# A change to a kernel

A Trainium2 kernel in raw Bass. Each change is traced through the code before it is run; then its result is given, and at the end why.

## The inputs

From the reference program:

~~~python
D_MODEL = 1024
BATCH = 1
SEQ = 256
DEPTH = 1
DEC_BATCH = 8
DEC_SEQ = 16
PAST_LEN = 256
CHUNK = 64
Q_BLOCK = 128
N_MEM = 256
H_MLA = 8
Q_LORA = 256
KV_LORA = 128
NOPE_DIM = 64
ROPE_DIM = 32
V_DIM = 64
ROPE_THETA = 10000.0
MLA_SCALE = (NOPE_DIM + ROPE_DIM) ** -0.5
H_FOX = 8
HD_FOX = 64
FOX_SCALE = HD_FOX ** -0.5
FORGET_BIAS_INIT = 3.0
H_MEM = 4
HD_MEM = 128
MEM_SCALE = HD_MEM ** -0.5
N_BRANCH = 3
N_EXPERTS = 64
TOP_K = 8
N_GROUPS = 8
TOPK_GROUPS = 4
D_EXPERT = 256
D_SHARED = 256
ROUTED_SCALE = 2.5
ALPHA = (2 * DEPTH) ** 0.25
BETA = (8 * DEPTH) ** -0.25
NORM_EPS = 1e-5
NEG_INF = -1e30
IN_WIDTHS = (Q_LORA, KV_LORA, ROPE_DIM, H_FOX * HD_FOX, H_FOX * HD_FOX, H_FOX * HD_FOX, H_FOX,
             H_MEM * HD_MEM, N_BRANCH * D_MODEL)
D_IN = sum(IN_WIDTHS)
kernel_name = "hybrid_mla_fox_memory_moe_stream_step"
~~~

The reference program's inputs, by name, type and shape:

~~~text
x_prompt: float32 [1, 256, 1024]
x_sample: float32 [8, 16, 1024]
mem_prompt: float32 [1, 256, 1024]
cache_mla_latent: float32 [1, 8, 256, 128]
cache_mla_krope: float32 [1, 8, 256, 32]
cache_fox_k: float32 [1, 8, 256, 8, 64]
cache_fox_v: float32 [1, 8, 256, 8, 64]
cache_fox_logf: float32 [1, 8, 256, 8]
cache_mem_k: float32 [1, 8, 256, 4, 128]
cache_mem_v: float32 [1, 8, 256, 4, 128]
ln1_g: float32 [1, 1024]
ln1_b: float32 [1, 1024]
w_in: float32 [1, 1024, 5544]
b_f: float32 [1, 8]
q_norm_g: float32 [1, 256]
w_q_up: float32 [1, 256, 768]
kv_norm_g: float32 [1, 128]
w_kv_up: float32 [1, 128, 1024]
w_mem_k: float32 [1, 1024, 512]
w_mem_v: float32 [1, 1024, 512]
w_br_mla: float32 [1, 512, 1024]
w_br_fox: float32 [1, 512, 1024]
w_br_mem: float32 [1, 512, 1024]
w_out: float32 [1, 1024, 1024]
ln2_g: float32 [1, 1024]
ln2_b: float32 [1, 1024]
w_router: float32 [1, 1024, 64]
router_bias: float32 [1, 64]
w_e_gate: float32 [1, 64, 1024, 256]
w_e_up: float32 [1, 64, 1024, 256]
w_e_down: float32 [1, 64, 256, 1024]
w_s_gate: float32 [1, 1024, 256]
w_s_up: float32 [1, 1024, 256]
w_s_down: float32 [1, 256, 1024]
~~~

## The kernel

This version passes the check below. Parts that the changes do not touch are left out, as marked.

~~~python
from contextlib import ExitStack
import numpy as np
import concourse.bass as bass
from concourse import mybir
F32 = mybir.dt.float32
I32 = mybir.dt.int32
ALU = mybir.AluOpType
ACT = mybir.ActivationFunctionType
AX = mybir.AxisListType.X
P = 128
D = 1024
KD = D // P
SEQ, NB, NQ, PAST, NMEM = 256, 8, 16, 256, 256
TT = 3
T = TT * P
H, HM = 8, 4
QL, KVL, RD, ND = 256, 128, 32, 64
CHUNK = 64
E, TOPK, NG, TG = 64, 8, 8, 4
FE = 256
CAP = 64
PAIRS = E // 2
CHUNK_CAP = 32
MORE = 92
FIXED = PAIRS + 1
LAST = PAIRS + MORE // 4
EARLY = PAIRS // 2 - 2
COLS = E + MORE + 16
# ... lines 29 to 76 left out
    half = RD // 2
    inv = np.float32(10000.0) ** (-np.arange(half, dtype=np.float32) / np.float32(half))
    pos = np.concatenate([np.arange(SEQ), PAST + np.arange(P) % NQ]).astype(np.float32)
# ... lines 80 to 127 left out
def plan():
# ... lines 129 to 137 left out
        for half in range(2):
# ... lines 139 to 204 left out
        for half in range(2):
            s.append(("T", "y", j, half))
    for j in range(TT):
# ... lines 208 to 231 stand in the diff
    U = units()
    PLAN = plan()
    WU = w_units()
    NW = 4
    pos_in = {}
    count = {"P": 0, "S": 0, "T": 0, "V": 0}
    for st in PLAN:
        if st[0] in count:
            pos_in[st] = count[st[0]]
            count[st[0]] += 1
    def done_at(*st):
        return pos_in[st] + 1
# ... lines 244 to 258 left out
    first_of = {"lat": 0, "fk": 2, "fv": 4, "fq": 6, "mq": 8, "mk": 10, "mv": 12, "g": 14, "br": 26, "out": 32, "s_gate": 36, "s_up": 37, "s_down": 38}
    with ExitStack() as ctx:
        def region(name, cols):
            return ctx.enter_context(nc.sbuf_tensor(name, [P, cols], F32))
        def sem(name):
            return ctx.enter_context(nc.semaphore(name))
# ... lines 265 to 267 left out
            def take(self, *shape):
                n = int(np.prod(shape))
                v = self.reg[:, self.at:self.at + n]
                self.at += n
                assert self.at <= self.cols, (self.at, self.cols)
                if len(shape) == 2:
                    v = v.rearrange("p (a b) -> p a b", b=shape[1])
                if len(shape) == 3:
                    v = v.rearrange("p (a b c) -> p a b c", b=shape[1], c=shape[2])
                return v
# ... lines 278 to 281 left out
        xT = region("xT", 3072)[:, :].rearrange("p (k t) -> p k t", k=KD)
        R_O = region("branch_out", o_cols)
        R_Y = region("merge", y_cols)
        R_W = region("weight_ring", w_cols)
        R_A = region("arena", a_cols)
        R_M = region("small", m_cols)
        idx = ctx.enter_context(nc.sbuf_tensor("idx", [P, 8], I32))
        table = ctx.enter_context(nc.sbuf_tensor("table", [1, 96], I32))
        def cc(name, rows=P):
            o, w = CST[name]
            return cst[0:rows, o:o + w]
# ... lines 293 to 345 left out
        M = Space(R_M, m_cols)
# ... lines 347 to 354 left out
        rt = M.take(3, 128)
# ... lines 356 to 373 left out
        N = Space(R_Y, y_cols)
        w_rt = N.take(KD, E)
        rb_b = N.take(E)
        sc, sel, masked, rep, mask, tmp3 = (N.take(TT, E) for _ in range(6))
        g8 = N.take(24, 8)
        gs, gm = N.take(24), N.take(24)
        TGP = R_W[:, 6144:6144 + TT * COLS * 3].rearrange("p (j x) -> p j x", j=TT)
        tgp = TGP.rearrange("p j (e c) -> p j e c", c=3)
        t8 = N.take(TT, TOPK)
        wsum = N.take(TT)
        counts, chunks, first, more_n = (N.take(1) for _ in range(4))
        over = N.take(10)
        offs = N.take(MORE)
        since, is_in, begun, shift = (N.take(MORE) for _ in range(4))
        pcol = [N.take(TT, 12) for _ in range(2)]
        info = N.take(LAST + 4, 2)
        now_info = N.take(2, 2)
        fresh = N.take(2)
        empty = N.take(1)
        XO = Space(R_O, o_cols)
        onehot = [XO.take(TT, 2, CAP) for _ in range(2)]
        after_onehot = XO.at
        xgT = [XO.take(KD, P) for _ in range(2)]
# ... lines 397 to 399 left out
        back = [XO.take(T) for _ in range(2)]
        xg = [R_M[:, mark_fr:mark_fr + D], R_W[:, 2 * D:3 * D]]
        yo = [R_W[:, i * D:(i + 1) * D] for i in range(2)]
# ... lines 403 to 408 stand in the diff
        ew_down = [v[:, 4096:6144].rearrange("p (m n) -> p m n", m=2) for v in ew]
        sh_gate, sh_upw = (R_W[:, i * 2048:(i + 1) * 2048].rearrange("p (k f) -> p k f", k=KD) for i in range(2))
# ... lines 411 to 413 left out
        ps = {r: [ctx.enter_context(nc.psum_tensor(f"ps_{r}{i}", [P, 512], F32)) for i in range(2)] for r in "PSTV"}
        done = {r: sem(f"{r}_done") for r in "PSTV"}
        free = {r: sem(f"{r}_free") for r in "PSTV"}
# ... lines 417 to 448 left out
        router_loaded = sem("router_loaded")
# ... lines 450 to 455 left out
        mask_ready = sem("mask_ready")
        count_ready = sem("count_ready")
        flag_ready = sem("flag_ready")
# ... lines 459 to 463 left out
        slots_done = sem("slots_done")
        idx_ready = sem("idx_ready")
        info_ready = sem("info_ready")
        back_ready = sem("back_ready")
# ... lines 468 to 470 left out
        xg_cleared = sem("xg_cleared")
# ... lines 472 to 480 left out
        yo_ready = sem("yo_ready")
        summed = sem("summed")
        added = sem("added")
        gathers_started = sem("gathers_started")
        now_copied = sem("now_copied")
# ... lines 486 to 491 stand in the diff
        last_added = sem("last_added")
        more_step = sem("more_step")
# ... lines 494 to 502 left out
        def if_more(eng):
            eng.wait_ge(flag_ready, 1)
# ... lines 505 to 508 left out
        tiles = [ps["V"][0], ps["V"][1], ps["S"][1]]
        block = ctx.enter_context(nc.Block())
        def w_load(eng, n):
            name, k0, c0, w = WU[n] if len(WU[n]) == 4 else WU[n] + (0, 0, 0)
            if n >= NW:
                ring = last_use[n - NW][0]
                eng.wait_ge(done[ring], done_at(*last_use[n - NW]))
# ... lines 516 to 526 left out
        def _(sp):
# ... lines 528 to 627 left out
            sp.wait_ge(flag_ready, 1)
# ... lines 629 to 647 left out
        def _(pool):
# ... lines 649 to 653 left out
            pool.wait_ge(free["P"], done_at("P", "fk", 2))
            store_pair(pool, "fox_k", fk_tok)
            pool.wait_ge(free["P"], done_at("P", "fv", 2))
            store_pair(pool, "fox_v", fv_tok)
            pool.wait_ge(free["P"], done_at("P", "mk", 1))
            pool.dma_start(flat_out("p_mem_k", 2), mk_tok).then_inc(stored, 16)
# ... lines 660 to 671 stand in the diff
                if not isinstance(n, int) or n >= 2:
                    pool.wait_ge(xg_turned, 2 * n - 2)
# ... lines 674 to 681 stand in the diff
            for n in range(2 * EARLY + 3, FIXED):
                gather(n, n % 2)
            pool.wait_ge(xg_loaded[0], 16 * (FIXED // 2 + 1))
            pool.wait_ge(xg_loaded[1], 16 * (FIXED // 2))
            with if_more(pool):
                for n in range(FIXED, FIXED + 3):
                    gather(n, n % 2)
# ... lines 689 to 694 left out
        def _(pe):
            mm = nc.tensor.matmul
            def bank(st):
                n = pos_in[st]
                if n >= 2:
                    pe.wait_ge(free[st[0]], n - 1)
                return ps[st[0]][n % 2]
            def w_wait(n):
                s = n % NW
                per = [32 if WU[m][0] == "lat" else 16 for m in range(n + 1) if m % NW == s]
                pe.wait_ge(w_loaded[s], sum(per))
                return wring[:, s]
# ... lines 707 to 791 left out
            def gate_products(n, k0):
                st = ("P", "g", n)
                out = bank(st) if k0 == 0 else ps["P"][pos_in[st] % 2]
                slot = w_wait(first_of["g"] + (n // TT) * 2 + k0 // 4)
                j = n % TT
                for k in (k0, k0 + 1):
                    last = mm(out[:, :], xT[:, k, j * P:(j + 1) * P], slot[:, k % 4, :], start=(k == 0), stop=(k == KD - 1))
                if k0 == KD - 2:
                    last.then_inc(done["P"], 1)
            def slot_tokens(n, par, quad=False):
                w = 12 if quad else 6
                pe.wait_ge(onehot_built, n + 1)
                for j in range(TT):
# ... lines 805 to 821 stand in the diff
                if ring == "T":
                    if key[0] == "x":
                        _, j, half = key
                        pe.wait_ge(x_loaded[j], 16)
                        out = bank(st)
# ... lines 827 to 909 left out
                elif ring == "P":
                    if key[0] == "lat":
                        pe.wait_ge(free["T"], done_at("T", "x", key[1], 1))
# ... lines 913 to 915 left out
                    elif key[0] in ("mk", "mv"):
                        pe.wait_ge(free["T"], done_at("T", "mem", 1, 1))
# ... lines 918 to 920 left out
                    elif key[0] == "qr":
                        j = key[1]
                        pe.wait_ge(free["T"], done_at("T", "lat", j))
                        pe.wait_ge(up_loaded, 32)
                        out = bank(st)
                        for k in range(2):
                            wv = w_q[:, k, :].rearrange("p (h c) -> p h c", h=H)[:, :, ND:ND + RD]
# ... lines 928 to 935 left out
                    elif key[0] == "qa":
                        h = key[1]
                        pe.wait_ge(free["P"], done_at("P", "qn", h))
                        pe.wait_ge(free["T"], done_at("T", "uk", 1))
                        out = bank(st)
                        mm(out[:, 0:T], wukT[0:64, h, :], qn_up[0:64, h % 2, :], start=True, stop=True).then_inc(done["P"], 1)
# ... lines 942 to 955 stand in the diff
                    n = key[0]
# ... lines 957 to 964 stand in the diff
                elif ring == "V":
                    if key[0] == "c":
                        out = bank(st)
                        if key[1] == "p":
                            pe.wait_ge(cst_loaded, 16)
                            pe.wait_ge(logf_ready, 1)
                            mm(out[0:40, 0:256], LFn[:, 0, :], cst[:, CST["tri"][0]:CST["tri"][0] + 256], start=True, stop=False)
                            last = mm(out[0:40, P:256], LFn[:, 1, :], cc("tri"), start=False, stop=True)
# ... lines 973 to 981 left out
                    elif key[0] == "ov":
                        kind, g, i, q, rows, keys = U[key[1]]
                        pe.wait_ge(free["V"], done_at("V", "o", key[1]))
# ... lines 985 to 994 left out
                    elif key[0] == "b":
                        _, br, cb, j = key
                        pe.wait_ge(free["T"], done_at("T", "o", len(U) - 1))
                        slot = w_wait(first_of["br"] + br * 2 + cb)
# ... lines 999 to 1002 left out
                    elif key[0] == "out":
                        _, j, half = key
                        pe.wait_ge(free["T"], done_at("T", "y", j, 1))
                        out = bank(st)
                        for k in range(KD):
                            if k % 4 == 0:
# ... lines 1009 to 1029 stand in the diff
                        w_wait(first_of["s_down"])
                        out = bank(st)
                        for m in range(2):
# ... lines 1033 to 1035 left out
            def turn(n, q, count):
                pe.wait_ge(xg_loaded[q], 16 * count)
# ... lines 1038 to 1042 left out
                        last = nc.tensor.transpose(ps["T"][half][:, k * P:(k + 1) * P], xv[:, half * 4 + k, :], ident)
                    last.then_inc(xg_turned, 1)
            def step(n, q, loaded, quad=False, turned=None, listed=False, lists=None):
                pe.wait_ge(xgT_ready, 2 * n + 2)
                for sems, w, bank, finished in ((gate_loaded, ew_gate, ps["P"][0], gate_done), (up_loaded2, ew_up, ps["P"][1], up_done)):
# ... lines 1048 to 1056 left out
                pe.wait_ge(idx_ready, n + 3 if lists is None else lists)
                for m in range(2):
                    last = nc.tensor.transpose(ps["S"][0][:, m * P:(m + 1) * P], hid.rearrange("c (f m) -> c m f", m=2)[:, m, :], ident)
                last.then_inc(hid_turned, 1)
                pe.wait_ge(yo_ready, 2 * n + 2)
                pe.wait_ge(back_ready, n + 1)
# ... lines 1063 to 1072 left out
                for half in range(2):
                    pe.wait_ge(added, 6 * n + 10 + half)
                    for m in range(2):
                        for r, wide, h in strips(q, quad):
# ... lines 1077 to 1086 stand in the diff
            for n in range(2 * EARLY, PAIRS):
                step(n, n % 2, [(n % 2, 32 * (n // 2 + 1))], turned=(n + 1) // 2 + 1, listed=n + 3 < FIXED, lists=min(n + 3, FIXED))
            step(PAIRS, 0, [(0, 32 * (PAIRS // 2 + 1)), (1, 32 * (PAIRS // 2 + 1))], quad=True, lists=FIXED)
            with if_more(pe):
                for n in range(FIXED, FIXED + 2):
                    slot_tokens(n, n % 2, True)
# ... lines 1093 to 1105 left out
        def _(act):
            chain = [0]
            def link(ins):
                chain[0] += 1
                ins.then_inc(act_step, 1)
                act.wait_ge(act_step, chain[0])
# ... lines 1112 to 1118 left out
            fn = nc.scalar.activation
# ... lines 1120 to 1122 left out
            for st in PLAN:
                ring, key = st[0], st[1:]
                if ring == "P":
# ... lines 1126 to 1166 left out
                    last.then_inc(free["P"], 1)
# ... lines 1168 to 1172 left out
                elif ring == "V" and key[0] == "b":
                    n = (key[1] * 2 + key[2]) * TT + key[3]
                    if n == 0:
                        store_gates()
                        act.wait_ge(gates_stored, 16 * 6 * TT)
                        act.wait_ge(free["V"], done_at("V", "o", len(U) - 1))
                        for m in range(2):
                            act.dma_start(egate[m], gates_dram[m]).then_inc(gates_loaded[m], 16)
                    if n + 2 < 6 * TT:
                        act.wait_ge(free["V"], done_at(*st))
                        act.dma_start(egate[n % 2], gates_dram[n + 2]).then_inc(gates_loaded[n % 2], 16)
                elif ring == "rms":
# ... lines 1185 to 1187 left out
                    fn(rst[:, :], rst[:, :], ACT.Exp, scale=-0.5).then_inc(rstd_ready, 1)
                    act.wait_ge(nz_ready, 1)
                    link(fn(lft[:, 2, :], lft[:, 1, :], ACT.Exp))
                    fn(lft[:, 3, :], lft[:, 2, :], ACT.Ln, bias=one).then_inc(lse_ready, 1)
                elif ring == "S":
                    n = key[0]
                    rows, nk = unit_stage(n)
                    act.wait_ge(max_ready, n + 1)
                    if n >= 3:
                        act.wait_ge(done["T"], done_at("T", "p", n - 3))
# ... lines 1198 to 1209 stand in the diff
                act.wait_ge(gate_done, n + 1)
                fn(sil, ps["P"][0][:, 0:256], ACT.Silu).then_inc(silu_ready, 1)
                act.wait_ge(back_ready, n + 2)
                for half in range(2):
                    act.wait_ge(down_done, 2 * n + half + 1)
                    fn(yo[q][:, half * 512:(half + 1) * 512], ps["V"][half][:, :], ACT.Copy, scale=now_info[:, q, 1:2])\
                        .then_inc(yo_ready, 1)
# ... lines 1217 to 1221 left out
            act.wait_ge(yo_ready, 2 * FIXED + 2)
            with if_more(act):
# ... lines 1224 to 1226 left out
                act.wait_ge(yo_ready, 2 * LAST + 2)
            act.sem_inc(pairs_over, 1)
            for j in range(TT):
                act.wait_ge(lnv_ready, TT + j + 1)
                link(fn(rst[:, j:j + 1], rt[:, 0, 2 * j + 1:2 * j + 2], ACT.Ln, bias=eps))
                fn(rst[:, j:j + 1], rst[:, j:j + 1], ACT.Exp, scale=-0.5).then_inc(rstd1_ready, 1)
        @block.vector
        def _(dve):
# ... lines 1235 to 1237 left out
            def link(ins):
                steps[now[0]] += 1
                ins.then_inc(now[0], 1)
                dve.wait_ge(now[0], steps[now[0]])
# ... lines 1242 to 1250 left out
            def prep(n):
# ... lines 1252 to 1255 left out
                if n >= 3:
                    dve.wait_ge(done["S"], n - 2)
                if kind == "fox" and (g == "s" or q == 0):
                    dve.wait_ge(free["V"], done_at("V", "c", g))
                if kind == "fox" and g == "p" and q == 0:
                    link(V.tensor_scalar(LH[i % 2], FX, cc("oh")[:, i:i + 1], None, ALU.mult))
                if g == "s" and kind == "fox":
                    ts = slice(256 + NQ * i, 256 + NQ * (i + 1))
# ... lines 1264 to 1269 left out
                if g == "s" and kind == "mem":
                    ts = slice(256 + NQ * i, 256 + NQ * (i + 1))
                    link(V.tensor_copy(qbd_mem[:, :, 0:NQ], mqT[:, :, ts]))
                dve.sem_inc(prep_ready, 1)
            def norm_stats(j):
# ... lines 1275 to 1277 left out
                V.bn_aggr(rt[:, 0, 2 * j:2 * j + 2], st6).then_inc(lnv_ready, 1)
            def norm_apply(j, base, ready):
                dve.wait_ge(rstd1_ready, base + j + 1)
                xv = x_sb[:, j, :]
# ... lines 1282 to 1288 stand in the diff
                link(V.tensor_tensor(sel, sc, rb_b.unsqueeze(1).to_broadcast([P, TT, E]), ALU.add))
                for j in range(TT):
                    for g in range(NG):
                        ins = V.max(g8[:, j * NG + g, :], sel[:, j, g * 8:(g + 1) * 8])
                link(ins)
                link(V.tensor_tensor(gs, g8[:, :, 0], g8[:, :, 1], ALU.add))
# ... lines 1295 to 1298 left out
                for j in range(TT):
                    V.tensor_tensor(more[j], gk[j], gi[j], ALU.is_gt)
                    ins = V.tensor_tensor(same[j], gk[j], gi[j], ALU.is_equal)
                link(ins)
                link(V.tensor_tensor(rep, rep, cc("before").unsqueeze(1).to_broadcast([P, TT, E]), ALU.mult))
                link(V.tensor_tensor(masked, masked, rep, ALU.add))
                for j in range(TT):
                    ins = V.tensor_reduce(gm[:, j * 8:(j + 1) * 8], more[j], AX, ALU.add)
# ... lines 1307 to 1310 left out
                for j in range(TT):
                    ins = V.tensor_tensor(grouped[j], sel[:, j, :].rearrange("p (g c) -> p g c", g=8), keep[j], ALU.mult)
                link(ins)
                link(V.tensor_scalar(gm, gm, 1.0, 1e30, ALU.subtract, ALU.mult))
                for j in range(TT):
                    ins = V.tensor_tensor(grouped[j], grouped[j], keep[j], ALU.add)
                link(ins)
                for j in range(TT):
                    ins = V.max(t8[:, j, :], masked[:, j, :])
                link(ins)
                for j in range(TT):
                    ins = V.match_replace(rep[:, j, :], t8[:, j, :], masked[:, j, :], -3e38)
                link(ins)
                V.tensor_tensor(mask, rep, masked, ALU.not_equal).then_inc(mask_ready, 1)
                dve.wait_ge(mask_ready, 1)
                link(V.tensor_tensor(rep, sc, mask, ALU.mult))
                link(V.tensor_reduce(wsum, rep, AX, ALU.add))
                link(V.reciprocal(wsum, wsum))
                for j in range(TT):
                    V.tensor_scalar(tgp[:, j, 0:E, 1], rep[:, j, :], wsum[:, j:j + 1], 2.5, ALU.mult, ALU.mult)
                    ins = V.tensor_scalar(tgp[:, j, 0:E, 0], mask[:, j, :], 0.0, cc("tok")[:, j:j + 1], ALU.mult, ALU.add)
# ... lines 1332 to 1356 stand in the diff
                    e = dve.value_load(table[0:1, i:i + 1], min_val=0, max_val=E - 1)
                    ins = V.tensor_copy(tgp[:, :, E + i:E + i + 1, :].rearrange("p j o c -> p j (o c)"),
                                        tgp[:, :, bass.ds(e, 1), :].rearrange("p j o c -> p j (o c)"))
                link(ins)
                at = tgp[:, :, E + lo:E + hi, 2]
                link(V.tensor_tensor(at, at, offs[:, lo:hi].unsqueeze(1).to_broadcast([P, TT, hi - lo]), ALU.subtract))
            def build_onehot(n, par, quad=False):
                strips_n, wide = (4, CHUNK_CAP) if quad else (2, CAP)
                first_col = E + (n - PAIRS) * 4 if quad else 2 * n
                V.tensor_copy(pcol[par][:, :, 0:3 * strips_n], tgp[:, :, bass.ds(first_col, strips_n), :].rearrange("p j h c -> p j (h c)"))\
                    .then_inc(column_copied, 1)
                dve.wait_ge(column_copied, n + 1)
                iota = cc("iota")[:, 0:wide].unsqueeze(1).to_broadcast([P, strips_n, wide])
                for j in range(TT):
                    pos = pcol[par][:, j, 0:3 * strips_n].rearrange("p (h c) -> p h c", c=3)[:, :, 2:3].to_broadcast([P, strips_n, wide])
                    oh = onehot[par][:, j].rearrange("p h c -> p (h c)").rearrange("p (h c) -> p h c", c=wide)
# ... lines 1373 to 1379 stand in the diff
                    V.tensor_copy(fresh[r:r + wide, 1:2], out[r:r + wide, 3 * h + 1:3 * h + 2])
                dve.wait_ge(empty_found, n + 1)
                V.scalar_tensor_tensor(fresh[:, 0:1], out[:, 0:1], -1.0, empty, ALU.add, ALU.add).then_inc(info_ready, 1)
                dve.wait_ge(info_ready, n + 1)
                V.tensor_copy(idx[:, par:par + 1], fresh[:, 0:1]).then_inc(idx_ready, 1)
# ... lines 1385 to 1391 stand in the diff
                    if key[0] in ("x", "mem", "y", "x1"):
                        dst = {"x": xT, "mem": memT, "y": yT, "x1": xT}[key[0]]
# ... lines 1394 to 1397 left out
                    elif key[0] == "lat":
                        ts = slice(key[1] * P, (key[1] + 1) * P)
# ... lines 1400 to 1414 left out
                    elif key[0] == "clat":
                        b = key[1]
                        n = next(i for i, u in enumerate(U) if u[:3] == ("mla", "s", b))
                        dve.wait_ge(done["S"], n - 2)
# ... lines 1419 to 1427 left out
                    elif key[0] == "o":
                        kind, g, i, q, rows, keys = U[key[1]]
                        sv = src[:, 0:P].rearrange("p (m c) -> p m c", m=4)
                        ts = slice(256 + NQ * i, 256 + NQ * (i + 1))
# ... lines 1432 to 1452 left out
                elif ring == "rms":
                    dve.wait_ge(free["P"], done_at("P", "lat", 2))
                    dve.wait_ge(vec_loaded, 48)
                    for j in range(TT):
                        link(V.tensor_tensor_reduce(scr, lat_raw[:, j, 0:QL], lat_raw[:, j, 0:QL], 1.0, 0.0,
                                                    ALU.mult, ALU.add, ssq[:, j:j + 1]))
                        ins = V.tensor_tensor_reduce(scr[:, 0:KVL], lat_raw[:, j, QL:QL + KVL], lat_raw[:, j, QL:QL + KVL],
# ... lines 1460 to 1471 left out
                    for j in range(TT):
                        V.scalar_tensor_tensor(qn[:, j, :], lat_raw[:, j, 0:QL], rst[:, j:j + 1], gq_b, ALU.mult, ALU.mult)
                        ins = V.scalar_tensor_tensor(latn[:, j, :], lat_raw[:, j, QL:QL + KVL], rst[:, 3 + j:4 + j], gkv_b,
# ... lines 1475 to 1494 left out
                elif ring == "fades":
# ... lines 1496 to 1498 left out
                    for sign, r in ((-1.0, 0), (1.0, 64)):
                        for tt in range(2):
                            V.tensor_scalar(LFc[:, tt, r:r + 64].rearrange("p (b h) -> p b h", h=H), old[:, tt], sign, None, ALU.mult)
                        ins = V.tensor_scalar(LFs[:, r:r + 64].rearrange("p (b h) -> p b h", h=H), new, sign, None, ALU.mult)
# ... lines 1503 to 1507 left out
                    V.tensor_reduce(mx[0:rows, n:n + 1], ps["S"][n % 2][0:rows, 0:nk * P], AX, ALU.max, negate=True)\
# ... lines 1509 to 1513 left out
                    dve.sem_inc(free["S"], 1)
# ... lines 1515 to 1520 left out
                elif ring == "V":
# ... lines 1522 to 1555 left out
                    elif key[0] == "ov":
# ... lines 1557 to 1560 left out
                        else:
                            ts = slice(256 + NQ * i, 256 + NQ * (i + 1))
                            last = V.tensor_copy(oT[:, 0, :, ts], src[:, 0:64].rearrange("p (m c) -> p m c", m=4))
                    elif key[0] == "b":
# ... lines 1565 to 1569 left out
                        if br:
                            dve.wait_ge(free["V"], done_at("V", "b", br - 1, cb, j))
                        if br == 0:
                            last = V.tensor_tensor(yv, src[:, :], e, ALU.mult)
                        else:
                            link(V.tensor_tensor(e, src[:, :], e, ALU.mult))
                            last = V.tensor_tensor(yv, yv, e, ALU.add)
                    elif key[0] == "out":
# ... lines 1578 to 1587 stand in the diff
                        last = V.tensor_copy(wsum[0:1, 1:2], wsum[0:1, 0:1])
                    elif key[0] == "shd":
                        _, j, half = key
                        dve.wait_ge(x1_stored, 16)
# ... lines 1592 to 1598 stand in the diff
                    dve.wait_ge(free["V"], done_at("V", "out", key[0], 1))
                    norm_stats(key[0])
                elif ring == "ln1apply":
# ... lines 1602 to 1612 stand in the diff
                    tables()
                elif ring == "shact":
                    dve.wait_ge(free["P"], done_at("P", "sh", 3))
                    V.tensor_tensor(sh_sil, sh_sil, sh_up, ALU.mult).then_inc(hidden_ready, 1)
            def take_turned(n, par):
                for half in range(2):
                    dve.wait_ge(xg_turned, 2 * n + half + 1)
                    V.tensor_copy(xgT[par][:, half * 4:half * 4 + 4, :], ps["T"][half][:, :].rearrange("p (k c) -> p k c", k=4)).then_inc(xgT_ready, 1)
            def pair(n, q, quad=False, turned=True, listed=True, built=True):
                dve.wait_ge(silu_ready, n + 1)
                dve.wait_ge(up_done, n + 1)
                V.tensor_tensor(hid, sil, ps["P"][1][:, 0:256], ALU.mult).then_inc(hid_ready, 1)
# ... lines 1625 to 1627 left out
                V.tensor_copy(hidT.rearrange("p m c -> p (m c)"), ps["S"][0][:, 0:256]).then_inc(hidT_ready, 1)
# ... lines 1629 to 1631 left out
                V.tensor_copy(now_info[:, q, :], info[:, bass.ds(n, 1), :].rearrange("p o c -> p (o c)")).then_inc(now_copied, 1)
                dve.wait_ge(now_copied, n + 1)
                V.tensor_scalar(back[q], tokens, now_info[:, q, 0:1], None, ALU.is_equal).then_inc(back_ready, 1)
                if listed:
                    copy_slots(n + 3, 1 - q, quad or (isinstance(n, int) and n + 3 >= PAIRS))
                if built:
                    if isinstance(n, int) and n + 4 == PAIRS:
                        more_columns(0, 4)
                    build_onehot(n + 4, q, quad or (isinstance(n, int) and n + 4 >= PAIRS))
# ... lines 1641 to 1647 stand in the diff
            copy_slots(2, 0)
            build_onehot(3, 1)
            with dve.Fori(0, EARLY) as i:
# ... lines 1651 to 1655 left out
            dve.wait_ge(back_ready, FIXED + 1)
            with if_more(dve):
# ... lines 1658 to 1670 left out
                dve.wait_ge(back_ready, LAST + 1)
# ... lines 1672 to 1708 left out
~~~

## The check

Each version is built for the chip and then run in the instruction-level simulator with its race detector on. The run must end, and the outputs must be finite and agree with the reference within bounds. A version can fail by a data race, a semaphore race, a deadlock, NaN or inf, wrong values, a read of memory that it has not written, or a refusal by the build. The simulator fills memory that was never written with NaN and refuses most reads of bytes that still belong to an earlier tile.

## Change 1, to the kernel above

~~~diff
--- before.py
+++ after.py
@@ -208,24 +208,18 @@
         s.append(("V", "out", j, 0))
         if j:
             s.append(("ln1apply", j - 1))
+        if j == TT - 1:
+            s += [("T", "x1", 0, 0), ("T", "x1", 0, 1)]
         s.append(("V", "out", j, 1))
         s.append(("ln1stats", j))
-        if j == TT - 1:
-            s += [("T", "x1", 0, 0), ("T", "x1", 0, 1), ("T", "x1", 1, 0), ("T", "x1", 1, 1)]
-    s.append(("ln1apply", TT - 1))
-    s += [("T", "x1", TT - 1, 0), ("T", "x1", TT - 1, 1)]
-    for j in range(TT):
-        s.append(("V", "router", j))
-    for m in range(4):
-        s.append(("P", "sh", m))
-    s.append(("route",))
-    for j in range(TT):
-        s.append(("V", "pos", j))
-    s.append(("tables",))
-    s.append(("first_slots",))
-    s.append(("shact",))
+    s += [("T", "x1", 1, 0), ("T", "x1", 1, 1), ("ln1apply", TT - 1), ("V", "rt", 0), ("shpiece", 0)]
+    s += [("T", "x1", TT - 1, 0), ("T", "x1", TT - 1, 1), ("V", "rt", 1), ("V", "router")]
+    s += [("P", "sh", 0), ("shpiece", 1), ("P", "sh", 1), ("route",), ("V", "pos"), ("shpiece", 2), ("P", "sh", 2)]
+    s += [("tables",), ("first_slots",), ("shpiece", 3), ("P", "sh", 3), ("shact",)]
     for j in range(TT):
         for half in range(2):
+            if 2 * j + half < 3:
+                s.append(("chunks", 2 * j + half))
             s.append(("V", "shd", j, half))
     return s
 def build(nc, a, outs):
@@ -403,6 +397,7 @@
         tokens = R_W[:, 3 * D:3 * D + T]
         SH = Space(R_O, o_cols, after_onehot)
         sh_sil, sh_up = SH.take(2, T), SH.take(2, T)
+        rT = SH.take(T)
         ew = [R_A[:, i * 6144:(i + 1) * 6144] for i in range(4)]
         ew_gate = [v[:, 0:2048].rearrange("p (k f) -> p k f", k=KD) for v in ew]
         ew_up = [v[:, 2048:4096].rearrange("p (k f) -> p k f", k=KD) for v in ew]
@@ -486,6 +481,8 @@
         tokens_loaded = sem("tokens_loaded")
         counts_copied = sem("counts_copied")
         chunks_ready = sem("chunks_ready")
+        chunks_done = sem("chunks_done")
+        tgp_cleared = sem("tgp_cleared")
         begun_ready = sem("begun_ready")
         pairs_over = sem("pairs_over")
         last_summed = sem("last_summed")
@@ -660,12 +657,13 @@
             pool.wait_ge(free["P"], done_at("P", "mv", 1))
             pool.dma_start(flat_out("p_mem_v", 2), mv_tok).then_inc(stored, 16)
             pool.wait_ge(stored, 16 * PROJ_STORES)
+            pool.wait_ge(done["V"], done_at("V", "out", TT - 1, 1))
+            nc.gpsimd.memset(TGP, 0.0).then_inc(tgp_cleared, 1)
+            pool.wait_ge(tgp_cleared, 1)
+            nc.gpsimd.memset(tgp[:, :, :, 2], -1.0).then_inc(tgp_cleared, 1)
+            nc.gpsimd.memset(xg[0], 0.0).then_inc(xg_cleared, 1)
+            nc.gpsimd.memset(back[1], 0.0).then_inc(back_ready, 1)
             pool.wait_ge(x1_stored, 16)
-            nc.gpsimd.memset(xg[0], 0.0)
-            nc.gpsimd.memset(back[1], 0.0).then_inc(back_ready, 1)
-            pool.wait_ge(done["P"], done_at("P", "sh", 3))
-            nc.gpsimd.memset(yo[1], 0.0).then_inc(yo_ready, 2)
-            nc.gpsimd.memset(xg[1], 0.0).then_inc(xg_cleared, 1)
             pool.wait_ge(xg_cleared, 1)
             def gather(n, q):
                 pool.wait_ge(idx_ready, n + 1)
@@ -674,8 +672,13 @@
                 pool.sem_inc(gathers_started, 1)
                 pool.indirect_dma_start(xg[q], None, x1_dram, bass.IndirectOffsetOnAxis(ap=idx[:, q:q + 1], axis=0),
                                         bounds_check=T - 1, oob_is_err=False).then_inc(xg_loaded[q], 16)
-            for n in range(3):
-                gather(n, n % 2)
+            gather(0, 0)
+            pool.wait_ge(done["P"], done_at("P", "sh", 3))
+            nc.gpsimd.memset(yo[1], 0.0).then_inc(yo_ready, 2)
+            nc.gpsimd.memset(xg[1], 0.0).then_inc(xg_cleared, 1)
+            pool.wait_ge(xg_cleared, 2)
+            gather(1, 1)
+            gather(2, 0)
             with pool.Fori(0, EARLY) as i:
                 for q in range(2):
                     gather(i * 2 + q + 3, 1 - q)
@@ -805,17 +808,34 @@
                     last = mm(ps["S"][0][:, 0:w], onehot[par][:, j].rearrange("p h c -> p (h c)"), pcol[par][:, j, 0:w],
                               start=(j == 0), stop=(j == TT - 1))
                 last.then_inc(slots_done, 1)
-            def more_chunks():
-                pe.wait_ge(mask_ready, 1)
-                for j in range(TT):
-                    last = mm(ps["S"][1][0:E, 0:1], mask[:, j, :], cc("ones")[:, 0:1], start=(j == 0), stop=(j == TT - 1))
-                last.then_inc(slots_done, 1)
-                pe.wait_ge(chunks_ready, 1)
-                mm(ps["S"][1][0:E, 0:1], cc("strict")[0:E, 0:E], chunks[0:E, :], start=True, stop=True).then_inc(slots_done, 1)
-                pe.wait_ge(begun_ready, 1)
-                mm(ps["S"][1][:, 0:MORE], cc("ones")[0:E, 0:P], shift[0:E, :], start=True, stop=True)
-                mm(ps["S"][0][0:1, 0:MORE], cc("tok")[0:E, 0:1], is_in[0:E, :], start=True, stop=True)
-                mm(ps["S"][0][0:1, MORE:MORE + 1], cc("ones")[0:E, 0:1], chunks[0:E, :], start=True, stop=True).then_inc(slots_done, 1)
+            def more_chunks(k):
+                if k == 0:
+                    pe.wait_ge(mask_ready, 1)
+                    for j in range(TT):
+                        last = mm(ps["S"][1][0:E, 0:1], mask[:, j, :], cc("ones")[:, 0:1], start=(j == 0), stop=(j == TT - 1))
+                    last.then_inc(chunks_done, 1)
+                elif k == 1:
+                    pe.wait_ge(chunks_ready, 1)
+                    mm(ps["S"][1][0:E, 0:1], cc("strict")[0:E, 0:E], chunks[0:E, :], start=True, stop=True).then_inc(chunks_done, 1)
+                else:
+                    pe.wait_ge(begun_ready, 1)
+                    mm(ps["S"][1][:, 0:MORE], cc("ones")[0:E, 0:P], shift[0:E, :], start=True, stop=True)
+                    mm(ps["S"][1][0:1, P:P + MORE], cc("tok")[0:E, 0:1], is_in[0:E, :], start=True, stop=True)
+                    mm(ps["S"][1][0:1, P + MORE:P + MORE + 1], cc("ones")[0:E, 0:1], chunks[0:E, :], start=True, stop=True).then_inc(chunks_done, 1)
+            def shared_products(m, first):
+                st = ("P", "sh", m)
+                out = bank(st) if first else ps["P"][pos_in[st] % 2]
+                if first:
+                    w_wait(first_of["s_gate"] + m // 2)
+                    pe.wait_ge(free["T"], done_at("T", "x1", 1, 1))
+                else:
+                    pe.wait_ge(free["T"], done_at("T", "x1", 2, 1))
+                ts = slice(0, 256) if first else slice(256, T)
+                wv = (sh_gate, sh_upw)[m // 2]
+                for k in range(KD):
+                    last = mm(out[:, ts], wv[:, k, (m % 2) * P:(m % 2 + 1) * P], xT[:, k, ts], start=(k == 0), stop=(k == KD - 1))
+                if not first:
+                    last.then_inc(done["P"], 1)
             pe.wait_ge(ident_loaded, 16)
             for st in PLAN:
                 ring, key = st[0], st[1:]
@@ -942,14 +962,9 @@
                     elif key[0] == "g":
                         gate_products(key[1], KD - 2)
                     elif key[0] == "sh":
-                        m = key[1]
-                        pe.wait_ge(free["T"], done_at("T", "x1", 2, 1))
-                        w_wait(first_of["s_gate"] + m // 2)
-                        out = bank(st)
-                        wv = (sh_gate, sh_upw)[m // 2]
-                        for k in range(KD):
-                            last = mm(out[:, 0:T], wv[:, k, (m % 2) * P:(m % 2 + 1) * P], xT[:, k, :], start=(k == 0), stop=(k == KD - 1))
-                        last.then_inc(done["P"], 1)
+                        shared_products(key[1], False)
+                elif ring == "shpiece":
+                    shared_products(key[0], True)
                 elif ring == "gpiece":
                     gate_products(*key)
                 elif ring == "S":
@@ -957,8 +972,8 @@
                     if n == 0:
                         pe.wait_ge(masks_loaded, 48)
                     scores(n)
-                elif ring == "tables":
-                    more_chunks()
+                elif ring == "chunks":
+                    more_chunks(key[0])
                 elif ring == "first_slots":
                     for n in range(2):
                         slot_tokens(n, n)
@@ -1009,21 +1024,29 @@
                                 slot = w_wait(first_of["out"] + half * 2 + k // 4)
                             last = mm(out[:, :], yT[:, k, j * P:(j + 1) * P], slot[:, k % 4, :], start=(k == 0), stop=(k == KD - 1))
                         last.then_inc(done["V"], 1)
+                    elif key[0] == "rt":
+                        ts = slice(256, T) if key[1] else slice(0, 256)
+                        pe.wait_ge(free["T"], done_at("T", "x1", 1 + key[1], 1))
+                        pe.wait_ge(router_loaded, 32)
+                        out = bank(st)
+                        for k in range(KD // 2):
+                            for h in range(2):
+                                last = mm(out[h * 64:(h + 1) * 64, ts], w_rt[:, h * 4 + k, :], xT[:, h * 4 + k, ts], start=(k == 0), stop=(k == KD // 2 - 1))
+                        last.then_inc(done["V"], 1)
                     elif key[0] == "router":
-                        j = key[1]
-                        pe.wait_ge(free["T"], done_at("T", "x1", 2, 1))
-                        pe.wait_ge(router_loaded, 32)
-                        out = bank(st)
-                        for k in range(KD):
-                            last = mm(out[:, 0:E], xT[:, k, j * P:(j + 1) * P], w_rt[:, k, :], start=(k == 0), stop=(k == KD - 1))
+                        out = bank(st)
+                        for j in range(TT):
+                            pe.wait_ge(free["V"], done_at("V", "rt", j // 2))
+                            last = mm(out[:, j * E:(j + 1) * E], rT[:, j * P:(j + 1) * P], cc("stack"), start=True, stop=True)
                         last.then_inc(done["V"], 1)
                     elif key[0] == "pos":
-                        j = key[1]
                         pe.wait_ge(mask_ready, 1)
                         out = bank(st)
-                        for jj in range(j):
-                            mm(out[:, 0:E], cc("ones")[:, 0:P], mask[:, jj, :], start=(jj == 0), stop=False)
-                        mm(out[:, 0:E], cc("strict"), mask[:, j, :], start=(j == 0), stop=True).then_inc(done["V"], 1)
+                        for j in range(TT):
+                            for jj in range(j):
+                                mm(out[:, j * E:(j + 1) * E], cc("ones")[:, 0:P], mask[:, jj, :], start=(jj == 0), stop=False)
+                            last = mm(out[:, j * E:(j + 1) * E], cc("strict"), mask[:, j, :], start=(j == 0), stop=True)
+                        last.then_inc(done["V"], 1)
                     elif key[0] == "shd":
                         _, j, half = key
                         pe.wait_ge(hidden_ready, 1)
@@ -1077,10 +1100,11 @@
                             last = mm(ps["V"][half][r:r + wide, :], hidT[:, m, r:r + wide],
                                       ew_down[h][:, m, half * 512:(half + 1) * 512], start=(m == 0), stop=(m == 1))
                     last.then_inc(down_done, 1)
-            for ring in "PTV":
-                pe.wait_ge(free[ring], count[ring])
+            pe.wait_ge(free["T"], count["T"])
             turn(0, 0, 1)
             slot_tokens(2, 0)
+            pe.wait_ge(free["P"], count["P"])
+            pe.wait_ge(free["V"], count["V"])
             with pe.Fori(0, EARLY) as i:
                 for q in range(2):
                     step(i * 2 + q, q, [(q, 32 * (i + 1))], turned=i + 1 + q, listed=True)
@@ -1198,12 +1222,16 @@
                     fn(prob[n % 3][0:rows, 0:nk * P], ps["S"][n % 2][0:rows, 0:nk * P], ACT.Exp, bias=mx[0:rows, n:n + 1],
                        accum_out=sm[0:rows, n:n + 1]).then_inc(exp_ready, 1)
                     store_gates()
+                elif ring == "T" and key[0] == "x1" and key[2]:
+                    act.wait_ge(done["T"], done_at(*st))
+                    fn(xT[:, 4:8, key[1] * P:(key[1] + 1) * P], ps["T"][pos_in[st] % 2][:, :].rearrange("p (k t) -> p k t", k=4), ACT.Copy)\
+                        .then_inc(free["T"], 1)
                 elif ring == "ln1stats":
                     j = key[0]
                     act.wait_ge(lnv_ready, j + 1)
                     link(fn(rst[:, j:j + 1], rt[:, 0, 2 * j + 1:2 * j + 2], ACT.Ln, bias=eps))
                     fn(rst[:, j:j + 1], rst[:, j:j + 1], ACT.Exp, scale=-0.5).then_inc(rstd1_ready, 1)
-                elif st == ("V", "router", 2):
+                elif st == ("V", "router"):
                     act.wait_ge(z_ready, 1)
                     fn(sel, sc, ACT.Exp, scale=-1.0).then_inc(ez_ready, 1)
             def pair(n, q):
@@ -1282,7 +1310,7 @@
                 link(V.scalar_tensor_tensor(xv, xv, rt[:, 0, 2 * j:2 * j + 1], lngb[:, 0:D], ALU.subtract, ALU.mult))
                 V.scalar_tensor_tensor(xv, xv, rst[:, j:j + 1], lngb[:, D:2 * D], ALU.mult, ALU.add).then_inc(ready, 1)
             def route():
-                link(V.memset(TGP, 0.0))
+                dve.wait_ge(tgp_cleared, 2)
                 dve.wait_ge(ez_ready, 1)
                 link(V.tensor_scalar(sel, sel, 1.0, None, ALU.add))
                 link(V.reciprocal(sc, sel))
@@ -1332,25 +1360,24 @@
                 link(ins)
                 link(V.tensor_scalar(tgp[:, :, 0:E, 0], tgp[:, :, 0:E, 0], 1.0, None, ALU.add))
             def tables():
-                dve.wait_ge(free["V"], done_at("V", "pos", TT - 1))
-                link(V.scalar_tensor_tensor(rep, tmp3, 1.0, mask, ALU.add, ALU.mult))
-                link(V.memset(tgp[:, :, :, 2], -1.0))
+                dve.wait_ge(free["V"], done_at("V", "pos"))
                 link(V.tensor_scalar(tgp[:, :, 0:E, 2], rep, -1.0, None, ALU.add))
-            def more_chunks():
-                dve.wait_ge(slots_done, 1)
-                link(V.tensor_copy(counts[0:E], ps["S"][1][0:E, 0:1]))
-                link(V.tensor_scalar(over[0:E], cc("chunks", E), counts[0:E], None, ALU.is_lt))
-                V.tensor_reduce(chunks[0:E], over[0:E], AX, ALU.add).then_inc(chunks_ready, 1)
-                dve.wait_ge(slots_done, 2)
-                link(V.tensor_copy(first[0:E], ps["S"][1][0:E, 0:1]))
-                link(V.tensor_scalar(since[0:E], cc("iota", E), first[0:E], None, ALU.subtract))
-                link(V.tensor_scalar(begun[0:E], since[0:E], 0.0, None, ALU.is_ge))
-                link(V.scalar_tensor_tensor(is_in[0:E], since[0:E], chunks[0:E], begun[0:E], ALU.is_lt, ALU.mult))
-                link(V.tensor_scalar(shift[0:E], since[0:E], float(CHUNK_CAP), float(CAP) - 4096.0, ALU.mult, ALU.add))
-                V.tensor_tensor(shift[0:E], shift[0:E], is_in[0:E], ALU.mult).then_inc(begun_ready, 1)
-                dve.wait_ge(slots_done, 3)
-                V.tensor_copy(table[0:1, 0:MORE + 1], ps["S"][0][0:1, 0:MORE + 1]).then_inc(flag_ready, 1)
-                link(V.tensor_scalar(offs, ps["S"][1][:, 0:MORE], 4096.0, None, ALU.add))
+            def more_chunks(k):
+                dve.wait_ge(chunks_done, k + 1)
+                if k == 0:
+                    link(V.tensor_copy(counts[0:E], ps["S"][1][0:E, 0:1]))
+                    link(V.tensor_scalar(over[0:E], cc("chunks", E), counts[0:E], None, ALU.is_lt))
+                    V.tensor_reduce(chunks[0:E], over[0:E], AX, ALU.add).then_inc(chunks_ready, 1)
+                elif k == 1:
+                    link(V.tensor_copy(first[0:E], ps["S"][1][0:E, 0:1]))
+                    link(V.tensor_scalar(since[0:E], cc("iota", E), first[0:E], None, ALU.subtract))
+                    link(V.tensor_scalar(begun[0:E], since[0:E], 0.0, None, ALU.is_ge))
+                    link(V.scalar_tensor_tensor(is_in[0:E], since[0:E], chunks[0:E], begun[0:E], ALU.is_lt, ALU.mult))
+                    link(V.tensor_scalar(shift[0:E], since[0:E], float(CHUNK_CAP), float(CAP) - 4096.0, ALU.mult, ALU.add))
+                    V.tensor_tensor(shift[0:E], shift[0:E], is_in[0:E], ALU.mult).then_inc(begun_ready, 1)
+                else:
+                    V.tensor_copy(table[0:1, 0:MORE + 1], ps["S"][1][0:1, P:P + MORE + 1]).then_inc(flag_ready, 1)
+                    link(V.tensor_scalar(offs, ps["S"][1][:, 0:MORE], 4096.0, None, ALU.add))
             def more_columns(lo, hi):
                 dve.wait_ge(flag_ready, 1)
                 for i in range(lo, hi):
@@ -1373,7 +1400,7 @@
                     ins = V.tensor_tensor(oh, iota, pos, ALU.is_equal)
                 ins.then_inc(onehot_built, 1)
             def copy_slots(n, par, quad=False):
-                dve.wait_ge(slots_done, n + 4)
+                dve.wait_ge(slots_done, n + 1)
                 out = ps["S"][0]
                 V.tensor_scalar(empty, out[:, 0:1], 0.0, cc("unused"), ALU.is_equal, ALU.mult).then_inc(empty_found, 1)
                 for h, (r, wide, _) in enumerate(strips(0, quad)):
@@ -1385,7 +1412,7 @@
                 V.tensor_copy(info[:, bass.ds(n, 1), :].rearrange("p o c -> p (o c)"), fresh)
             for st in PLAN:
                 ring, key = st[0], st[1:]
-                if ring == "T":
+                if ring == "T" and not (key[0] == "x1" and key[2]):
                     dve.wait_ge(done["T"], done_at(*st))
                     src = ps["T"][pos_in[st] % 2]
                     src4 = src[:, :].rearrange("p (k t) -> p k t", k=4)
@@ -1578,10 +1605,14 @@
                         _, j, half = key
                         cs = slice(half * 512, (half + 1) * 512)
                         last = V.scalar_tensor_tensor(x_sb[:, j, cs], x_sb[:, j, cs], ALPHA, src[:, :], ALU.mult, ALU.add)
+                    elif key[0] == "rt":
+                        ts = slice(256, T) if key[1] else slice(0, 256)
+                        last = V.tensor_copy(rT[:, ts], src[:, ts])
                     elif key[0] == "router":
-                        last = V.tensor_copy(sc[:, key[1], :], src[:, 0:E])
+                        last = V.tensor_copy(sc.rearrange("p j e -> p (j e)"), src[:, 0:TT * E])
                     elif key[0] == "pos":
-                        last = V.tensor_copy(tmp3[:, key[1], :], src[:, 0:E])
+                        last = V.scalar_tensor_tensor(rep.rearrange("p j e -> p (j e)"), src[:, 0:TT * E], 1.0,
+                                                      mask.rearrange("p j e -> p (j e)"), ALU.add, ALU.mult)
                     elif key[0] == "flag":
                         link(V.tensor_reduce(wsum[0:1, 0:1], src[0:1, 0:P], AX, ALU.max))
                         V.tensor_copy(flag_i[0:1, 0:1], wsum[0:1, 0:1]).then_inc(flag_ready, 1)
@@ -1592,7 +1623,7 @@
                         cs = slice(half * 512, (half + 1) * 512)
                         last = V.scalar_tensor_tensor(x_sb[:, j, cs], x_sb[:, j, cs], ALPHA, src[:, :], ALU.mult, ALU.add)
                     last.then_inc(free["V"], 1)
-                    if key == ("router", 2):
+                    if key == ("router",):
                         dve.wait_ge(free["V"], done_at(*st))
                         dve.sem_inc(z_ready, 1)
                 elif ring == "ln1stats":
@@ -1602,11 +1633,13 @@
                     dve.wait_ge(ln_loaded, 32)
                     norm_apply(key[0], 0, x1_ready)
                 elif ring == "first_slots":
-                    more_chunks()
                     build_onehot(0, 0)
+                    build_onehot(1, 1)
                     copy_slots(0, 0)
-                    build_onehot(1, 1)
                     copy_slots(1, 1)
+                    build_onehot(2, 0)
+                elif ring == "chunks":
+                    more_chunks(key[0])
                 elif ring == "route":
                     route()
                 elif ring == "tables":
@@ -1641,7 +1674,6 @@
             def add_tile(k):
                 xv = x_sb[:, k // 2, (k % 2) * 512:(k % 2 + 1) * 512]
                 return V.tensor_tensor(xv, xv, tiles[k % 3][:, :], ALU.add)
-            build_onehot(2, 0)
             dve.sem_inc(added, 6)
             dve.wait_ge(tokens_loaded, 16)
             take_turned(0, 0)
~~~

### Trace

1. The hunks in order.
- Plan: x1 of tile 0 moves before `("V","out",2,1)`. New stages `rt`, `shpiece`, one `router`, one `pos`, and `chunks` 0 to 2 among the `shd` stages.
- `rT`: 384 columns in R_O after the onehot buffers.
- Semaphores `chunks_done`, `tgp_cleared`.
- Pool: clears TGP, xg[0], back[1] after the last `out`. yo[1] and xg[1] are cleared after `sh` 3, between gathers 0 and 1.
- PE: `more_chunks(k)` in ps S[1], `shared_products` in two token ranges, `rt`, `router`, `pos` in one V bank each, and later waits on P and V.
- ACT: copies the second half of each x1 transpose and increments `free["T"]`.
- DVE: no TGP clear, split `more_chunks`, `copy_slots` waits `n + 1`, skips x1 second halves, and new order in `first_slots`.

2. Space: SH takes 2·384 + 2·384 + 384 = 1920 columns from `after_onehot`. The two xgT buffers there take 2·8·128 = 2048, so `rT` ends before `back`. The pool's early clear of back[1] does not touch `rT`, provided 397 to 399, left out, do not move the start back. xgT is written by `take_turned`, after the router's use of `rT` on DVE's path. This closes.

3. TGP clear: TGP is R_W columns 6144 to 7692 (3·172·3 = 1548), which is ring slot 3. Units 36, 37, 38 (shared weights) use slots 0, 1, 2; the last `out` unit, 35, uses slot 3. The pool waits `done["V"]` for `out` 2,1, the last reader. Pool's second memset waits `tgp_cleared` 1, and DVE's `route` waits 2. Closed by `dve.wait_ge(tgp_cleared, 2)`.

4. Clears of yo[1] (columns 1024 to 2048) and xg[1] (2048 to 3072): these lie in the shared gate and up weights. `pool.wait_ge(done["P"], done_at("P", "sh", 3))` closes that. `xg_cleared` reaches 1 then 2, both from pool. Whether xg[0], at `mark_fr`, is idle after `out` 2,1 rests on lines left out.

5. `rt`: for h = 0 and 1 the output is partitions 0 to 63 and 64 to 127 of one bank, different quadrants. The Trainium skill's PSUM page makes zero regions bank × quadrant, so interleaving the two `start=True` groups does no harm. `router` adds the halves through `cc("stack")`; its definition is in lines left out, so nothing is concluded about it. `router` and `pos` finish each column group before starting the next, so a clear of bits does not break a finished sum.

6. `shared_products`: piece one writes columns 0 to 255, piece two 256 to 383 of the same bank. The first group is complete when the second starts, and `done["P"]` is incremented only at the second. Closes.

7. `chunks`: PE chunk 0 increments `chunks_done` to 1; DVE reads S[1] and gives `chunks_ready`; PE chunk 1 waits for it; chunk 2 waits `begun_ready`. DVE meets the same stages in the same plan order, between `shd` copies, so there is no cycle. In chunk 2, columns 0 to 91 and 128 to 220 are disjoint and complete. Closes.

8. `free["T"]`: who may increment it now? DVE does for first halves, and ACT by `fn(xT[:, 4:8, ...` with `.then_inc(free["T"], 1)` for second halves. Let a = x1 0,0 at position n0, b = 0,1 at n0+1, c = 1,0 at n0+2, d = 1,1 at n0+3. Through `bank`, `pe.wait_ge(free[st[0]], n - 1)`, c waits for n0+1 and d for n0+2. The exact x1 lines on PE are left out; the shown `x` stage uses `bank(st)`, and `ps["T"][pos_in[st] % 2]` in the new copy shows the same alternation.

9. Does anything order a's increment before b's? ACT for b waits only `act.wait_ge(done["T"], done_at(*st))`. DVE first does `out` 2,0 and `ln1apply` 1, then a. PE issues transposes a and b without either consumer finishing. So ACT's increment for b can be the one that brings the count to n0+1 while DVE has not yet read a. PE would then write c over a's bank. An x1_ready wait for tile 1 would come from `ln1apply` 1, which DVE runs before a, so it does not order a.

10. For d the wait of n0+2 can be met by a and c from DVE while ACT still reads b. So the waits name a count that different increments can meet. The engines are independent processors, as the Trainium skill's big-picture page states, so issue order gives nothing between ACT and DVE. Running time may hide it: PE does the `out` 2,1 products between b and c. That is no ordering.

11. Waits at full counts, such as `free["T"]` for x1 1,1 in `rt` 0, need a to d all done, since e = x1 2,0 is issued later. Those are sound.

12. `first_slots`: PE runs `slot_tokens(0, 0)` then `slot_tokens(1, 1)`, both into `ps["S"][0]`. The second waits only `pe.wait_ge(onehot_built, n + 1)`, that is 2. Before, DVE ran `copy_slots(0, 0)` ahead of `build_onehot(1, 1)`, so count 2 implied that copy was issued earlier on DVE. Now DVE runs build 0, build 1, copy 0. Count 2 arrives before copy 0 reads S[0].

13. Copy 0 waits `slots_done` 1; PE can then write S[0] for slot 1 while DVE reads slot 0's lists. No printed wait stands between, and the loop body ends at `slot_tokens(n, n)`. This is a second fault, a data race on one PSUM bank, and it can give wrong lists. `slot_tokens(2, 0)` needs count 3, built after copy 1, and is sound on that count.

14. `slots_done` itself: the chunk increments moved to `chunks_done`, so copy n waits n + 1, matching one increment per slot list. Closes.

15. Weighing: two faults. The T-ring wait is met first in the plan, at x1 of tile 1, and two unordered engines can meet it; the same hole permits a bank overwrite. The S[0] overwrite in `first_slots` comes later in the run. The forecast is a failure reported as a semaphore race on `free["T"]`, with a data race as the nearest alternative.

Verdict before the run: it fails with a semaphore race (chance of passing: 5 in 100).

### Result

The version failed with a semaphore race.

~~~text
SemaphoreRace: PE (I-4405) waits for semaphore $106 T_free >= 153, which can be met by Activation (I-6035) (incremented it to 153) and also by DVE (I-7790) (incremented it to 154): on hardware the wait may pass after either.
~~~

## Trying a fix

Step 9 found it: 153 is likely n0+1 in PE's `bank` wait for x1 1,0, Activation's 153 being b and DVE's 154 being a. Consumers must take turns; step 10's wait then closes too. Steps 12 and 13 need order as well, and `back_ready` (Pool, DVE) is given it too.

~~~diff
--- before.py
+++ after.py
@@ -666,4 +666,5 @@
             pool.wait_ge(x1_stored, 16)
             pool.wait_ge(xg_cleared, 1)
+            pool.wait_ge(back_ready, 1)
             def gather(n, q):
                 pool.wait_ge(idx_ready, n + 1)
@@ -977,4 +978,6 @@
                 elif ring == "first_slots":
                     for n in range(2):
+                        if n:
+                            pe.wait_ge(idx_ready, 1)
                         slot_tokens(n, n)
                 elif ring == "V":
@@ -1224,4 +1227,5 @@
                     store_gates()
                 elif ring == "T" and key[0] == "x1" and key[2]:
+                    act.wait_ge(free["T"], pos_in[st])
                     act.wait_ge(done["T"], done_at(*st))
                     fn(xT[:, 4:8, key[1] * P:(key[1] + 1) * P], ps["T"][pos_in[st] % 2][:, :].rearrange("p (k t) -> p k t", k=4), ACT.Copy)\
@@ -1414,4 +1418,6 @@
                 ring, key = st[0], st[1:]
                 if ring == "T" and not (key[0] == "x1" and key[2]):
+                    if key[0] == "x1":
+                        dve.wait_ge(free["T"], pos_in[st])
                     dve.wait_ge(done["T"], done_at(*st))
                     src = ps["T"][pos_in[st] % 2]
~~~

Each x1 copy now follows every earlier `free["T"]` increment, so each later increment comes after those that PE's waits count. The plan order admits no cycle. PE writes list 1 only after copy 0 has read `ps["S"][0]`, and Pool's `back_ready` increment precedes gather 0, on which DVE's first one depends. No count or space total changes. The remaining risk is a hidden fault in left-out lines, such as what still uses `xg[0]` at its early clear. Chance of passing: 77 in 100.

The patched version failed with a data race.

~~~text
RaceCondition: Single-core race (core 0)
WRITE(merge) without proper synchronization with prior op READ(merge) which is DVE instruction #718, but this WRITE is only synchronized with DVE instructions through #717.
Prior Instruction I-7934 : DVE TensorCopy out=[dt.float32@merge_set+2541:[[3072, 128], [1, 2]]] in=[dt.float32@merge_set+2663:[[3072, 128], [1, 2]]] 
Current Instruction I-7937 : DVE TensorCopy out=[dt.float32@merge_set+2664:[[3072, 64], [1, 1]]] in=[dt.float32@ps_S0_set+1:[[512, 64], [1, 1]]] 
~~~

### A second try, on top of the first

The semaphore race is gone and a fault it hid now shows. DVE's I-7934 is the last line of `copy_slots(0, 0)`: it reads `fresh` (merge 2663 and 2664) into `info` (2541 on). I-7937 is copy 1's first write of `fresh[r:r + wide, 1:2]`, column 2664 from S[0] column 1. Between them DVE's waits reach only #717, since copy 0 waits `info_ready` before its last copies and the `info` copy, #718, has no increment. Before the change, `build_onehot(1, 1)` stood between the two copies, and its `column_copied` wait followed #718. Putting the builds first removed it. A repair needs a completion wait on #718. Linking that copy in `first_slots` keeps the new order. Copy 2 already follows the `column_copied` wait of `build_onehot(2, 0)`.

~~~diff
--- before.py
+++ after.py
@@ -1414,5 +1414,5 @@
                 dve.wait_ge(info_ready, n + 1)
                 V.tensor_copy(idx[:, par:par + 1], fresh[:, 0:1]).then_inc(idx_ready, 1)
-                V.tensor_copy(info[:, bass.ds(n, 1), :].rearrange("p o c -> p (o c)"), fresh)
+                return V.tensor_copy(info[:, bass.ds(n, 1), :].rearrange("p o c -> p (o c)"), fresh)
             for st in PLAN:
                 ring, key = st[0], st[1:]
@@ -1642,5 +1642,5 @@
                     build_onehot(0, 0)
                     build_onehot(1, 1)
-                    copy_slots(0, 0)
+                    link(copy_slots(0, 0))
                     copy_slots(1, 1)
                     build_onehot(2, 0)
~~~

`link` increments the DVE step semaphore on the `info` copy and waits for it, so copy 1 cannot write `fresh` before that read ends. The wait depends on DVE alone and cannot deadlock, and the step count is kept by `link` itself. Other calls of `copy_slots` ignore the returned instruction. The first try's waits stay. Later stages, such as the chunk products beside the `shd` copies and the pair loops, had likely not all run yet and may hide another fault. Chance of passing: 80 in 100.

The patched version passed the check.

The run confirms the wait on copy 0's last read of `fresh`; the patched version was not run on a chip. The second try's reason for #717 needs a correction: the `info_ready` wait covers only the instruction before #717, which is the `idx` copy. #717 itself is covered by copy 1's wait for `slots_done` 2, which PE reaches only after the first try's `idx_ready` wait. Together the patches cure both reported faults. They give up the overlap of the ACT and DVE `x1` copies, which now take turns, and some of that between slot list 1 and copy 0. DVE's wait for `x1` 0,0 is not needed. No run tested the `idx_ready` or the `back_ready` wait alone; the argument for the first is in steps 12 and 13.

## Why change 1 failed

For a wait like this one, for at least a count that increments of 1 reach, an increment that it did not count must be ordered after the wait or after the increments that it counted. The message applies this: the wait may pass after either. Before change 1 the printed T branch of DVE took every stage, so one engine raised `free["T"]` in plan order.

The second fault follows another rule: a DVE write over bytes that an earlier DVE instruction reads needs an explicit drain or a wait that covers the completion of that read, such as one on it or on a later DVE instruction, because the check does not take DVE's issue order as enough. No run shows whether a chip would meet this second fault: both copies run on one engine, whose queue is in order.

The results on a chip could be wrong (not run): PE could overwrite a bank still being read, and the PSUM page says such a collision is not arbitrated.

The trace in hindsight. The forecast was right. Steps 8 to 10 decided it, and they hold. The result confirms the race that they drew although the `x1` lines on PE were left out. Steps 2 and 4 also rested on left-out lines (397 to 399, `mark_fr`), as did step 5 (`cc("stack")`); the pass is consistent with them. The fault of steps 12 and 13 was never reported by a run; the patched version rules it out by `pe.wait_ge(idx_ready, 1)`. Steps 12 and 13 looked at the new order in `first_slots` for its effect on PE only. The same order also removed the wait that stood between two copies sharing `fresh`, which the first try's run showed and no step had named.

To carry over. When a change lets two engines increment the same semaphore, check for each wait whether an increment that it does not count can come before one that it counts; in a PSUM ring, the bank that PE reuses may then still be being read. When it also reorders calls on one engine, check which wait inside a moved call had protected a shared scratch tile.
